# A change to a kernel

A Trainium2 kernel in raw Bass. Each change is traced through the code before it is run; then its result is given, and at the end why.

## The inputs

From the reference program:

~~~python
D_MODEL = 1024
BATCH = 1
SEQ = 256
DEPTH = 1
DEC_BATCH = 8
DEC_SEQ = 8
PAST_LEN = 256
PAGE_SIZE = 128
PLE_DIM = 256
BRANCH_WIDTH = D_MODEL
A_WIDTH = BRANCH_WIDTH
A_GROUPS = 4
A_GROUP_WIDTH = A_WIDTH // A_GROUPS
CHUNK = 128
N_HEADS = 16
HEAD_DIM = BRANCH_WIDTH // N_HEADS
N_KV_HEADS = 4
HEADS_PER_KV = N_HEADS // N_KV_HEADS
CMP_LEN = 32
CMP_STRIDE = 16
CMP_HIDDEN = 256
SEL_LEN = 64
SEL_TOP = 16
SEL_QBLOCK = 64
WINDOW = 512
WIN_QBLOCK = 128
N_BUCKETS = 32
MAX_DISTANCE = 128
N_GROUPS = 4
EXPERTS_PER_GROUP = 8
N_EXPERTS = N_GROUPS * EXPERTS_PER_GROUP
TOP_K = 2
D_EXPERT = 512
MOE_BLOCK = 128
N_KV_SLOTS = 6
N_CACHE_SLOTS = 4
KV_COLS = N_KV_SLOTS * N_KV_HEADS * HEAD_DIM
NSA_GATE_COLS = 3 * N_HEADS
MERGE_GATE_COLS = 2 * D_MODEL
SPLIT_POINTS = (A_WIDTH, 2 * A_WIDTH, 2 * A_WIDTH + BRANCH_WIDTH,
                2 * A_WIDTH + BRANCH_WIDTH + KV_COLS,
                2 * A_WIDTH + BRANCH_WIDTH + KV_COLS + NSA_GATE_COLS)
EPS = 1e-6
NEG = -1e30
~~~

The reference program's inputs, by name, type and shape:

~~~text
x_prompt: float32 [1, 256, 1024]
x_sample: float32 [8, 8, 1024]
cache_kv: float32 [1, 21, 128, 4, 4, 64]
state_win_kv: float32 [1, 8, 256, 2, 4, 64]
page_table: int32 [8, 2]
p_prompt: float32 [1, 1, 256, 256]
p_sample: float32 [1, 8, 8, 256]
rel_bias: float32 [32, 16]
norm_mix: float32 [1, 1024]
w_in: float32 [1, 1024, 6704]
v_norm: float32 [1, 1024]
w_spatial: float32 [1, 4, 128, 128]
b_spatial: float32 [1, 4, 128]
pe_cmp: float32 [1, 2, 32, 64]
w_phi1: float32 [1, 2, 2048, 256]
w_phi2: float32 [1, 2, 256, 64]
w_branch: float32 [1, 2, 1024, 1024]
w_out: float32 [1, 1024, 1024]
norm_ffn: float32 [1, 1024]
w_router_group: float32 [1, 1024, 4]
b_router_group: float32 [1, 4]
w_router_expert: float32 [1, 1024, 32]
b_router_expert: float32 [1, 32]
w_exp_gate: float32 [1, 32, 1024, 512]
w_exp_up: float32 [1, 32, 1024, 512]
w_exp_down: float32 [1, 32, 512, 1024]
norm_ple: float32 [1, 1024]
w_ple_gate: float32 [1, 1024, 1024]
w_ple_proj: float32 [1, 256, 1024]
final_norm: float32 [1024]
~~~

## The kernel

This version passes the check below. Parts that the changes do not touch are left out, as marked.

~~~python
from contextlib import ExitStack
import numpy as np
import concourse.bass as bass
from concourse import mybir
F32 = mybir.dt.float32
I32 = mybir.dt.int32
U32 = mybir.dt.uint32
ALU = mybir.AluOpType
ACT = mybir.ActivationFunctionType
AX = mybir.AxisListType
D = 1024
KT = D // 128
NP, NS, NB = 256, 64, 8
NQ = NS // NB
N = NP + NS
PAST = 256
H, G, HPG, DH = 16, 4, 4, 64
# ... lines 18 to 29 left out
TILES = ((0, 128), (128, 128), (256, 64))
# ... lines 31 to 57 left out
    big = half + (np.log(nf / half) / np.float32(np.log(MAX_DISTANCE / half)) * half).astype(np.int32)
    bucket = np.where(n < half, n, np.minimum(big, BUCKETS - 1))
    hot = np.zeros((BUCKETS + 1, TABN), np.float32)
    hot[bucket, np.arange(TABN)] = dist >= 0
    hot[BUCKETS] = dist < 0
    other = np.where(np.arange(NB)[:, None] == s[None, :] // NQ, 0.0, NEG).astype(np.float32)
    return c, hot, other
def psum_plan():
    jobs = [("cols", 1)]
    jobs += [(("hT", k), 1) for k in range(KT)]
    jobs += [(("kv", 0, 0), 1), ("rs", 1), (("kv", 0, 1), 1), (("kv", 0, 2), 2), ("tab", 1)]
    jobs += [(("kv", c, s), 1 + (s == 2)) for c in (1, 2) for s in range(3)]
    jobs += [("gates", 3), ("ktn", 1)]
    jobs += [(("xt", s, kv), 1) for s in range(NSEQ) for kv in range(2)]
    jobs += [(("h1", kv, hid, half), 1 + (half == 1) + (kv == 1)) for kv in range(2) for hid in range(2) for half in (1, 0)]
    jobs += [(("kc", half), 2) for half in range(2)] + [(("ktp", 0), 1), (("ktp", 1), 1), ("vcs", 1), ("vcp", 1)]
    jobs += [(("q", m), 2) for m in range(KT)]
    jobs += [(("v", 0, 0), 1)] + [(("sc", qt), 2) for qt in range(2)] + [("scs", 1)]
    jobs += [(("pct", 0), 1), (("pct", 1), 1), ("pcts", 1)]
    before, jobs = jobs, []
# ... lines 78 to 83 stand in the diff
            jobs.append((("o", i - 3), 1))
    for b in range(NB + 1):
        if b < NB:
            jobs += [(("ktb", b, 0), 1), (("ktb", b, 1), 1)]
        if b >= 2:
            jobs += [(("ot", b - 2), 2)]
        if b >= 1:
            jobs += [(("pts", b - 1, 0), 2), (("pts", b - 1, 1), 2)]
        if b < NB:
            jobs += [(("ss", b), 1), (("sn", b), 1)]
        if b >= 1:
            jobs += [(("os", b - 1), 1)]
    jobs += [(("ot", NB - 1), 2)]
    attention, jobs = jobs, []
    between = [(("v", c, t), 1 + (t == 2)) for c in range(2) for t in range(3)][1:] + [(("gm", m), 1) for m in range(2 * KT)]
    between += [(("u", m), 1) for m in range(2)]
    jobs += [("ws", 1)] + [(("u", m), 1) for m in (2, 3)] + [("wss", 1)] + [(("u", m), 1) for m in range(4, KT)]
    jobs += [(("mx", m), 2) for m in range(KT)]
    jobs += [(("br", j, m), 1) for j in range(2) for m in range(KT)]
    jobs += [(("ppT", k), 1) for k in range(2)]
    jobs += [(("xo", 0, 0), 1), (("xo", 1, 0), 1), (("xo", 0, 2), 2), (("hT2", 0, 0), 1), (("hT2", 0, 1), 1), (("xo", 1, 2), 2)]
    jobs += [(("router", 0), 1), (("xo", 0, 1), 1), (("hT2", 2, 0), 1), (("hT2", 2, 1), 1), (("router", 2), 1)]
    jobs += [(("xo", 1, 1), 1), (("hT2", 1, 0), 1), (("hT2", 1, 1), 1), (("router", 1), 1)]
    proj = [("rank", 1)] + [(("pp", c, t), 1) for t in range(2) for c in range(2)] + [(("pp", 2), 1)]
    sums = [(("cb", t, c), 1) for t in range(2) for c in range(2)] + [(("cb", 2), 2)]
# ... lines 109 to 120 left out
    assign(jobs, range(8))
# ... lines 122 to 137 left out
def build(nc, x_prompt, x_sample, cache_kv, state_win_kv, page_table, p_prompt, p_sample, rel_bias,
# ... lines 139 to 148 left out
    with ExitStack() as ctx:
# ... lines 150 to 155 left out
        ps = ctx.enter_context(nc.psum_tensor("ps", [128, 8, 512], F32))
# ... lines 157 to 169 left out
        obT = reg_o[:, 0:2560].rearrange("p (m n) -> p m n", m=KT)
# ... lines 171 to 181 left out
        reg_v = sb("reg_v", [128, 12 * DH])
        vcs = reg_v[:, 0:8 * DH].rearrange("p (a d) -> p a d", a=8)
        vcp = reg_v[:, 8 * DH:12 * DH].rearrange("p (a d) -> p a d", a=G)
# ... lines 185 to 189 left out
        obT_flat = obT[:, :, :].rearrange("p m n -> p (m n)")
# ... lines 191 to 215 left out
        kvp = reg_k[:, 1024:3072].rearrange("p (l s n) -> p l s n", l=2, s=2)
# ... lines 217 to 220 left out
        wsT = reg_k[:, 3840:4352].rearrange("p (g n) -> p g n", g=4)
        wssT = reg_k[:, 4352:4608].rearrange("p (g n) -> p g n", g=4)
# ... lines 223 to 240 left out
        p_turned = [early[:, 6144:6656], early[:, 6656:7680]]
        gain_v = reg_kt[:, :]
        pct = reg_pc[:, :].rearrange("p (q g n) -> p q g n", q=2, g=G)
# ... lines 244 to 312 left out
        def filled(eng, job):
            bank, full, _, _ = plan[job]
            eng.wait_ge(bank_full[bank], full)
            return ps[:, bank, :]
        def release(ins, job):
            ins.then_inc(bank_read[plan[job][0]], 1)
        def evacuated(eng, job):
            bank, _, _, read = plan[job]
            eng.wait_ge(bank_read[bank], read)
# ... lines 322 to 337 left out
        def _(sp):
# ... lines 339 to 431 left out
            sp.dma_start(pp_rows[NP:N, :].rearrange("r (c n) -> c r n", c=2), pp_rows_sb[2]).then_inc(pp_out, 16)
# ... lines 433 to 439 left out
            def load_part(part, done, sems):
                sp.wait_ge(done, 1)
                for j in range(2):
                    src = exp_src[j][0, 3].rearrange("(p m) n -> p (m n)", p=128)
                    cols_ = slice(2048 * part, 2048 * part + 2048)
# ... lines 445 to 475 left out
            for t, (t0, rows) in enumerate(TILES):
                sp.dma_start(pp[0:rows, t, :], pp_rows[t0:t0 + rows, :]).then_inc(pp_in, 16)
# ... lines 478 to 488 left out
        def _(pe):
            def begin(job):
                bank, _, read, _ = plan[job]
                if read:
                    pe.wait_ge(bank_read[bank], read)
                return ps[:, bank, :]
            def finish(ins, job):
                ins.then_inc(bank_full[plan[job][0]], 1)
            def x_part(k, t):
                t0, rows = TILES[t]
                out = begin(("hT", k)) if t == 0 else ps[:, plan[("hT", k)][0], :]
                return pe.transpose(out[:, t0:t0 + rows], x[0:rows, t, 128 * k:128 * k + 128], ident[0:rows, 0:rows])
# ... lines 501 to 508 left out
            def turned_tile(t):
                t0, rows = TILES[t]
                for half in range(2):
                    pe.wait_ge(x2_done, 2 * t + half + 1)
                    out = begin(("hT3", t, half))
                    for k in range(4):
                        c0 = 512 * half + 128 * k
                        last = pe.transpose(out[:, rows * k:rows * k + rows], x[0:rows, t, c0:c0 + 128], ident[0:rows, 0:rows])
# ... lines 517 to 523 left out
            def projected_sample():
                out = begin(("pp", 2))
                for k in range(2):
                    for c in range(2):
                        last = pe.matmul(out[64 * c:64 * c + 64, :], pT[:, k, NP:N], w_proj[k][:, 512 * c:512 * c + 512],
# ... lines 529 to 557 left out
            def by_token(job, stationary, w, t, n_k=KT, cols_=slice(0, 512)):
                t0, rows = TILES[t]
                out = begin(job)
                for k in range(n_k):
                    if rows == 64 and n_k == KT:
                        last = two_halves(out, stationary[:, k, t0:t0 + rows], w[:, k, cols_], k)
                    else:
                        last = pe.matmul(out[0:rows, 0:512], stationary[:, k, t0:t0 + rows], w[:, k, cols_],
# ... lines 566 to 589 left out
            for c in range(3):
                w = slots[0][:, 0:4096].rearrange("p (k n) -> p k n", k=8) if c == 0 else chunk_k(("kv", c))
                for s in range(3):
                    out = begin(("kv", c, s))
                    rows = (128, 128, 64)[s]
                    for k in range(KT):
# ... lines 596 to 599 left out
                        if s == 2:
                            last = two_halves(out, hT[:, k, NP:N], w[:, k, :], k)
                        else:
                            last = pe.matmul(out[0:rows, :], hT[:, k, s:NP:2] if c == 0 else hT[:, k, 128 * s:128 * s + 128], w[:, k, :],
                                             start=(k == 0), stop=(k == KT - 1))
                    finish(last, ("kv", c, s))
                    if (c, s) == (0, 0):
# ... lines 607 to 609 left out
                        for t, (t0, n) in enumerate(TILES):
                            pe.matmul(out[:, t0:t0 + n], cst[0:n, K_UP + 127:K_UP + 128].broadcast_to([n, 128]),
# ... lines 612 to 627 left out
            for t, (t0, rows) in enumerate(TILES):
                for k in range(KT):
                    last = pe.matmul(out[0:rows, 48 * t:48 * t + 48], hT[:, k, t0:t0 + rows], wgn[:, k, :],
# ... lines 631 to 677 left out
            for half in range(2):
                out = begin(("kc", half))
                for hid in range(2):
                    last = pe.matmul(out[0:DH, 0:18 * NC], w2[:, 0, hid, :],
# ... lines 682 to 684 left out
            for gp in range(2):
                out = begin(("ktp", gp))
                for s in range(2):
                    for l in range(2):
                        last = pe.transpose(out[:, (2 * s + l) * 128:(2 * s + l) * 128 + 128],
                                            kvp[:, l, s, 128 * gp:128 * gp + 128], ident)
# ... lines 691 to 694 left out
            for job, first, n in (("vcs", 0, 8), ("vcp", 8, 4)):
                out = begin(job)
                for blk in range(n):
                    r = 4 * (first + blk)
                    for hid in range(2):
                        last = pe.matmul(out[:, DH * blk:DH * blk + DH],
# ... lines 701 to 708 left out
            def v_part(n):
                c, t, k = n // 24, n // 8 % 3, n % 8
                t0, rows = TILES[t]
# ... lines 712 to 716 left out
                if t == 2:
                    ins = two_halves(out, hT[:, k, NP:N], w, k)
                else:
                    ins = pe.matmul(out, hT[:, k, t0:t0 + rows], w, start=(k == 0), stop=(k == KT - 1))
# ... lines 721 to 743 left out
            for qt in range(2):
                pe.wait_ge(pc_ready, qt + 1)
                out = begin(("pct", qt))
# ... lines 747 to 749 left out
                finish(last, ("pct", qt))
# ... lines 751 to 761 left out
            def gm_parts(first, count):
                for n in range(first, first + count):
# ... lines 764 to 768 left out
                    c0 = 512 * k + 128 * (m % 4)
                    ins = pe.matmul(ps[:, plan[("gm", m)][0], 0:N], slots[chunk_count(("gm", c))[0]][:, c0:c0 + 128],
# ... lines 771 to 773 left out
            def u_parts(first, count):
                for n in range(first, first + count):
                    m, k = n // 8, n % 8
                    if n == 0:
                        chunk(pe, ("u", 0))
                    if k == 0:
                        begin(("u", m))
                    c0 = 512 * k + 128 * m
                    ins = pe.matmul(ps[:, plan[("u", m)][0], 0:N], slots[chunk_count(("u", 0))[0]][:, c0:c0 + 128],
                                    hT[:, k, :], start=(k == 0), stop=(k == 7))
                    if k == 7:
                        finish(ins, ("u", m))
            evacuated(pe, ("ktp", 0))
            evacuated(pe, ("ktp", 1))
            evacuated(pe, "vcp")
            evacuated(pe, ("pct", 0))
            evacuated(pe, ("pct", 1))
            for i in range(19):
                if i < 16:
                    j, pair, hh, qt, w_ = unit(i)
                    for a in range(2):
# ... lines 795 to 800 stand in the diff
                    v_part(first)
                if 2 <= i <= 17:
                    j, pair, hh, qt, w_ = unit(i - 2)
                    pe.wait_ge(p_ready, i - 1)
                    for n in range(qt + 1):
                        out = begin(("pt", i - 2, n))
                        for part in range(4):
                            c0 = 512 * n + 128 * part
                            last = pe.transpose(out[:, 128 * part:128 * part + 128], p_ring[(i - 2) % 3][:, c0:c0 + 128], ident)
                        finish(last, ("pt", i - 2, n))
                if fill:
                    v_part(first + 1)
                if i >= 3:
                    j, pair, hh, qt, w_ = unit(i - 3)
                    for n in range(qt + 1):
                        evacuated(pe, ("pt", i - 3, n))
                    out = begin(("o", i - 3))
                    n_kt = qt + 1
                    for s in range(2):
# ... lines 820 to 831 stand in the diff
                out = begin(("ot", c))
                finish(pe.transpose(out[0:DH, 0:128], o_rows[c % 2], ident), ("ot", c))
            evacuated(pe, "ktn")
            evacuated(pe, "vcs")
            evacuated(pe, "pcts")
            for b in range(NB + 1):
                if b < NB:
                    pe.wait_ge(keys_in[b % 2], 48 * (b // 2 + 1))
                    for gp in range(2):
                        out = begin(("ktb", b, gp))
                        for s, stage in enumerate((slc_in, win_in)):
                            for l in range(2):
                                last = pe.transpose(out[:, (2 * s + l) * 128:(2 * s + l) * 128 + 128],
                                                    stage[b % 2][:, l, 128 * gp:128 * gp + 128], ident)
                        finish(last, ("ktb", b, gp))
                    gm_parts(16 * b, 4)
                if b >= 2:
                    turn_sample(b - 2)
                if b == NB:
                    u_parts(0, 8)
# ... lines 852 to 877 left out
                if b >= 1:
# ... lines 879 to 887 left out
                    for n, (keys, col, values) in enumerate(parts):
                        for g in range(G):
                            pe.matmul(out[32 * g:32 * g + 32, 0:DH], pts[c % 2][keys, col + 32 * g:col + 32 * g + 32],
                                      values[:, DH * g:DH * g + DH], start=(n == 0), stop=False)
                    for g in range(G):
                        last = pe.matmul(out[32 * g:32 * g + 32, 0:DH], pcts[r:r + 32, c // 4, 32 * g:32 * g + 32],
                                         vcs[r:r + 32, 2 * g + c // 4, :], start=False, stop=True)
                    finish(last, ("os", c))
                if b == NB:
                    u_parts(12, 4)
            turn_sample(NB - 1)
            pe.wait_ge(ws_in_s, 16)
            out = begin("ws")
            for g in range(4):
                last = pe.transpose(out[:, 128 * g:128 * g + 128], ws_in[:, g, :], ident)
            finish(last, "ws")
            for c in range(2):
                w = chunk_k(("u", c))
                for m in range(2 if c == 0 else 0, 4):
                    by_channel(("u", 4 * c + m), w, m, hT)
                if c == 0:
                    evacuated(pe, "ws")
                    out = begin("wss")
                    finish(pe.matmul(out[0:64, 0:256], cst[0:NQ, K_REP:K_REP + 64],
                                     wsT[0:NQ, :, 0:NQ].unsqueeze(2).broadcast_to([NQ, 4, NB, NQ]), start=True, stop=True), "wss")
            evacuated(pe, "wss")
            pe.wait_ge(v_ready, 3)
            for m in range(KT):
# ... lines 916 to 923 stand in the diff
            for j in range(2):
                for c in range(2):
                    w = chunk_k(("br", j, c))
                    for m in range(4):
                        by_channel(("br", j, 4 * c + m), w, m, uT if j == 0 else obT, "mx" if (j, c, m) == (0, 0, 0) else None)
            pe.wait_ge(p_in_s, 32)
            for k in range(2):
                out = begin(("ppT", k))
                for t, (t0, rows) in enumerate(TILES):
                    last = pe.transpose(out[:, t0:t0 + rows], p_in[0:rows, t, 128 * k:128 * k + 128], ident[0:rows, 0:rows])
                finish(last, ("ppT", k))
            def mixed_out(c, t, ks=range(KT)):
                t0, rows = TILES[t]
                w = chunk_k(("xo", c))
                if ks[0] == 0:
                    begin(("xo", c, t))
                out = ps[:, plan[("xo", c, t)][0], :]
                for k in ks:
                    if (c, t) == (0, 0):
                        pe.wait_ge(normed, k + 1)
                    if t == 2:
                        last = two_halves(out, mergedT[:, k, t0:t0 + rows], w[:, k, :], k)
                    else:
                        last = pe.matmul(out, mergedT[:, k, t0:t0 + rows], w[:, k, :], start=(k == 0), stop=(k == KT - 1))
                if ks[-1] == KT - 1:
                    finish(last, ("xo", c, t))
            def turned_half(t, half):
                t0, rows = TILES[t]
                pe.wait_ge(x1_done, 2 * (0, 2, 1)[t] + half + 1)
                out = begin(("hT2", t, half))
                for k in range(4):
                    c0 = 512 * half + 128 * k
                    last = pe.transpose(out[:, rows * k:rows * k + rows], x[0:rows, t, c0:c0 + 128], ident[0:rows, 0:rows])
                finish(last, ("hT2", t, half))
            def routed(t, half):
                t0, rows = TILES[t]
# ... lines 960 to 963 left out
                for k in range(4 * half, 4 * half + 4):
                    last = pe.matmul(out[0:rows, 0:40], hT[:, k, t0:t0 + rows], wr[:, k, :],
# ... lines 966 to 1007 left out
            def gather(bufs, out, s_ready, count, s_done):
# ... lines 1009 to 1013 left out
                for c in range(2):
                    c0 = 512 * c
                    pe.matmul(out[64 * c:64 * c + 64, 0:256], bufs[0:64, 2, :], xn2[0:64, 2, c0:c0 + 256], start=False, stop=True)
                    last = pe.matmul(ps[64 * c:64 * c + 64, 6, 256:512], bufs[64:128, 2, :], xn2[64:128, 2, c0 + 256:c0 + 512],
# ... lines 1018 to 1024 left out
            def turn_sel(i, bank):
                pe.wait_ge(selw_ready, i + 1)
                for t, (t0, rows) in enumerate(TILES):
                    last = pe.transpose(ps[:, bank, t0:t0 + rows], selw[0:rows, t, :], ident[0:rows, 0:rows])
                last.then_inc(sel_turned, 1)
            def gate_up(w_gate, w_up, xb, out, halfway=None):
                ws_ = [w.rearrange("p (k n) -> p k n", k=8) for w in (w_gate, w_up)]
                for k in range(KT):
                    for part in range(2):
                        last = pe.matmul(out[64 * part:64 * part + 64, :], xb[:, k, :], ws_[part][:, k, :],
# ... lines 1035 to 1179 left out
        def _(act):
# ... lines 1181 to 1207 left out
            for k in range(1, KT, 2):
                src = filled(act, ("hT", k))
                release(act.activation(hT[:, k, :], src[:, 0:N], ACT.Copy, scale=cols[:, k:k + 1]), ("hT", k))
# ... lines 1211 to 1214 left out
            release(act.activation(kvc[:, :, :, 1, :], src.rearrange("p (s g d) -> p s g d", s=2, g=G), ACT.Copy, scale=rtok[:, 1:2]), ("kv", 0, 1))
            for c in (1, 2):
                src = filled(act, ("kv", c, 1))
                release(act.activation(kvp[:, 1, c - 1, :], src, ACT.Copy, scale=stat[:, 0, 3, 1:2]), ("kv", c, 1))
            src = filled(act, "gates")
            for t, (t0, n) in enumerate(TILES):
                release(act.activation(gates[0:n, t, :], src[0:n, 48 * t:48 * t + 48], ACT.Sigmoid, scale=stat[0:n, 0, 3, t:t + 1]), "gates")
            for s in range(NSEQ):
                src = filled(act, ("xt", s, 1))
                release(act.activation(xt[:, 1, :, s:s + 3 * NSEQ + 1:NSEQ, :], src.rearrange("p (g c j) -> p j g c", g=G, j=8), ACT.Copy), ("xt", s, 1))
# ... lines 1225 to 1243 left out
            release(act.activation(kT[1].rearrange("p s n -> p (s n)"), src, ACT.Copy), ("ktp", 1))
            act.wait_ge(qs_zero, 1)
            for m in range(KT):
                src = filled(act, ("q", m))
                g, hh = m // 2, 2 * (m % 2) + 1
                base = 64 * (g % 2)
                act.activation(qT[base:base + 64, 4 * (g // 2) + hh, :], src[64:128, 0:N], ACT.Copy, scale=0.125)
                release(act.activation(qs[base:base + 64, :, g, hh * NQ:hh * NQ + NQ],
                                       src[64:128, NP:N].rearrange("p (b t) -> p b t", b=NB), ACT.Copy, scale=0.125), ("q", m))
            def copy_v(n):
# ... lines 1254 to 1256 left out
                if t == 2:
                    for half in range(2):
                        c0 = 512 * c + 256 * half
                        release(act.activation(v[t][0:64, c0:c0 + 256], src[64 * half:64 * half + 64, 0:256], ACT.Copy), ("v", c, t))
                else:
                    release(act.activation(v[t][0:rows, 512 * c:512 * c + 512], src[0:rows, :], ACT.Copy), ("v", c, t))
            for n in range(3):
                act.wait_ge(csub, n + 1)
                if n < 2:
                    c = 7 if n == 0 else NC
                    act.activation(scm[:, :, 0:c], scm[:, :, 0:c], ACT.Exp).then_inc(cexp, 1)
                else:
                    act.activation(scm[:, 0:NB, :], scm[:, 0:NB, :], ACT.Exp).then_inc(cexp, 1)
            copy_v(0)
            copy_v(1)
            def copy_gm(m):
                src = filled(act, ("gm", m))
                release(act.activation(gmT[m // KT][:, m % KT, :], src[:, 0:N], ACT.Copy), ("gm", m))
            for i in range(18):
                if i < 16:
                    w_, o = 128 * (i % 2 + 1), 48 + 16 * (i % 3)
                    for a in range(2):
                        evacuated(act, ("s", i, a))
                        for s in range(2):
                            n = 2 * a + s
                            p_ = p_ring[i % 3][:, w_ * n:w_ * n + w_]
# ... lines 1283 to 1288 stand in the diff
                        if i >= 4:
                            filled(act, ("o", i - 4))
                        release(act.activation(p_turned[i % 2][:, 512 * n:512 * n + 512], src, ACT.Copy), ("pt", i - 2, n))
                if i in (4, 8, 12):
                    copy_v(i // 4 + 1)
            copy_v(5)
            evacuated(act, ("s", 15, 1))
            for b in range(NB + 1):
                if b < NB:
                    src = filled(act, ("ktb", b, 1))
                    if b >= 2:
                        filled(act, ("ss", b - 2))
                    release(act.activation(ktb[b % 2][:, 1].rearrange("p s l t -> p (s l t)"), src, ACT.Copy), ("ktb", b, 1))
                if b >= 1:
                    src = filled(act, ("pts", b - 1, 0))
                    if b >= 3:
                        filled(act, ("os", b - 3))
                    else:
                        filled(act, ("o", 15))
                    release(act.activation(pts[(b - 1) % 2][:, 0:256], src[:, 0:256], ACT.Copy), ("pts", b - 1, 0))
                    release(act.activation(pts[(b - 1) % 2][0:64, 256:384], src[0:64, 256:384], ACT.Copy), ("pts", b - 1, 0))
# ... lines 1310 to 1339 left out
            def copy_turned(t, half):
                t0, rows = TILES[t]
                src = filled(act, ("hT2", t, half))
                release(act.activation(hT[:, 4 * half:4 * half + 4, t0:t0 + rows],
                                       src[:, 0:4 * rows].rearrange("p (k n) -> p k n", k=4), ACT.Copy), ("hT2", t, half))
# ... lines 1345 to 1347 left out
            for k in range(2):
                src = filled(act, ("ppT", k))
                release(act.activation(pT[:, k, :], src[:, 0:N], ACT.Copy), ("ppT", k))
# ... lines 1351 to 1353 left out
            for c in range(2):
                src = filled(act, ("xo", c, 2))
                release(act.activation(xo_half[:, c, :], src[64:128, 0:256], ACT.Copy), ("xo", c, 2))
# ... lines 1357 to 1363 left out
            act.activation(xn2[:, 1, :].rearrange("p (m q) -> p m q", m=KT), x[:, 1, :].rearrange("p (q m) -> p m q", m=KT),
                           ACT.Copy, scale=stat[:, 2, 3, 1:2]).then_inc(xn_act, 1)
            def copy_projected(c, t):
                src = filled(act, ("pp", c, t))
                release(act.activation(pp_rows_sb[t][:, 512 * c:512 * c + 512], src, ACT.Copy), ("pp", c, t))
# ... lines 1369 to 1377 left out
            def activated(i, par, last_one=False):
# ... lines 1379 to 1381 left out
                if not last_one:
                    act.wait_ge(gathered, e + 2)
                    act.activation(xg, ps[:, 1 - par, :], ACT.Copy).then_inc(xg_ready, 1)
            def result(i, par, first=False):
# ... lines 1386 to 1388 left out
                act.activation(ye[par], ps[:, 4 + par, :], ACT.Copy).then_inc(ye_ready, 1)
            def rows_back_to_x(t):
                rms = stat[:, 2, 2, t:t + 1]
                if t == 0:
                    act.wait_ge(rms_ready, 4)
                    act.wait_ge(down_done, 2)
                    link(act.activation(stat[64:128, 2, 2, 2:3], stat[0:64, 2, 2, 2:3], ACT.Copy))
                if t < 2:
                    c, m = (2, 4) if t == 0 else (1, 8)
                    act.activation(x[:, t, :].rearrange("p (q c m) -> p c m q", c=c, m=m), xn2[:, t, :].rearrange("p (c m q) -> p c m q", c=c, m=m),
                                   ACT.Copy, scale=rms).then_inc(x1_back, 1)
                    return
                for r in range(2):
                    half = slice(64 * r, 64 * r + 64)
                    act.activation(x[0:64, 2, :].rearrange("p (q c m) -> p c m q", c=2, m=4)[:, :, 2 * r:2 * r + 2, :],
                                   xn2[half, 2, :].rearrange("p (c m q) -> p c m q", c=2, m=4)[:, :, 2 * r:2 * r + 2, :],
                                   ACT.Copy, scale=rms[half]).then_inc(x1_back, 1)
            act.sem_inc(ye_ready, 2)
            act.wait_ge(gathered, 1)
            act.activation(xg, ps[:, 0, :], ACT.Copy).then_inc(xg_ready, 1)
            copy_projected(1, 1)
            src = filled(act, ("pp", 2))
            release(act.activation(pp_rows_sb[2], src, ACT.Copy), ("pp", 2))
# ... lines 1412 to 1432 left out
            act.activation(ye[1], ps[:, 5, :], ACT.Copy).then_inc(ye_ready, 1)
            act.wait_ge(ranked, 1)
            most = act.value_load(route[:, :].bitcast(I32)[0:1, 1019:1020], min_val=0, max_val=N)
            with act.If(most > SLOTS):
                act.wait_ge(combined, 2)
                act.sem_inc(ov["ye"], 1)
                with act.Fori(0, NE) as e:
                    for blk in range(EXTRA):
                        n = e * EXTRA + blk + 1
                        act.wait_ge(ov["gathered"], n)
                        act.activation(xg, ps[:, 4, :], ACT.Copy).then_inc(ov["xg"], 1)
# ... lines 1444 to 1447 left out
                        act.activation(ye[0], ps[:, 5, :], ACT.Copy).then_inc(ov["ye"], 1)
# ... lines 1449 to 1456 left out
            def copy_x2(t):
                t0, rows = TILES[t]
                src = filled(act, ("hT3", t, 1))
                for k in range(4):
                    ins = act.activation(hT[:, 4 + k, t0:t0 + rows], src[:, rows * k:rows * k + rows], ACT.Copy, scale=cols[:, 20 + k:21 + k])
# ... lines 1462 to 1464 left out
            release(act.activation(cb_half, src[64:128, :], ACT.Copy), ("cb", 2))
# ... lines 1466 to 1474 left out
            for t in range(3):
                rows = TILES[t][1]
                rs = stat[0:rows, 3, 3, t:t + 1]
                for c in range(2):
                    src = filled(act, ("pg", c, t))
                    if t == 2:
                        for half in range(2):
                            c0 = 512 * c + 256 * half
                            release(act.activation(pgate[0:64, t, c0:c0 + 256], src[64 * half:64 * half + 64, 0:256], ACT.Sigmoid,
# ... lines 1484 to 1492 left out
        def _(dve):
# ... lines 1494 to 1498 left out
            def rstd(n, squared=None, count=None, ts=slice(0, 3)):
                dve.wait_ge(sq_done, squared or 3 * (n + 1))
                dve.tensor_scalar(stat[:, n, 1, ts], stat[:, n, 0, ts], 1.0 / D, EPS, ALU.mult, ALU.add).then_inc(var_ready, 1)
# ... lines 1502 to 1523 left out
            for c in range(3):
# ... lines 1525 to 1527 left out
                else:
                    release(dve.tensor_scalar(kvp[:, 0, c - 1, :], src, stat[:, 0, 3, 0:1], None, ALU.mult), ("kv", c, 0))
                src = filled(dve, ("kv", c, 2))
                for half in range(2):
                    c0, part = 512 * c + 256 * half, slice(64 * half, 64 * half + 64)
                    release(dve.tensor_scalar(kvs[0:64, c0:c0 + 256], src[part, 0:256], rtok[part, 2:3], None, ALU.mult), ("kv", c, 2))
# ... lines 1534 to 1569 left out
            src = filled(dve, "vcp")
            release(dve.tensor_copy(vcp[:, :, :].rearrange("p a d -> p (a d)"), src[:, 0:256]), "vcp")
            dve.memset(qs.rearrange("p b g n -> p (b g n)"), 0.0).then_inc(qs_zero, 1)
            dve.wait_ge(qs_zero, 1)
            for m in range(KT):
                src = filled(dve, ("q", m))
                g, hh = m // 2, 2 * (m % 2)
                base = 64 * (g % 2)
                dve.tensor_scalar(qT[base:base + 64, 4 * (g // 2) + hh, :], src[0:64, 0:N], 0.125, None, ALU.mult)
                release(dve.tensor_scalar(qs[base:base + 64, :, g, hh * NQ:hh * NQ + NQ],
                                          src[0:64, NP:N].rearrange("p (b t) -> p b t", b=NB), 0.125, None, ALU.mult), ("q", m))
# ... lines 1581 to 1584 left out
            for qt in range(2):
# ... lines 1586 to 1589 left out
                for par in range(2):
                    out = scm.rearrange("p (g r h) c -> p g r h c", g=2, r=2)[:, :, par, :, 0:n]
                    bias = tz.rearrange("p (g r h) e -> p g r h e", g=2, r=2)[:, :, par, :, e0:e0 + 16 * n - 15:16]
                    release(dve.tensor_tensor(out, src[:, par, :, :, 0:n], bias, ALU.add), job)
# ... lines 1594 to 1598 left out
                link(dve.tensor_reduce(small[:, 32:48], sc_, AX.X, ALU.add))
# ... lines 1600 to 1609 left out
            release(dve.tensor_tensor(sc_, src, bias, ALU.add), "scs")
# ... lines 1611 to 1614 left out
            link(dve.tensor_reduce(small[:, 32:40], sc_, AX.X, ALU.add))
# ... lines 1616 to 1623 left out
            dve.tensor_tensor(bn, bn, bs[:, PAST:PAST + NQ].unsqueeze(1).broadcast_to([128, NB * NB, NQ]), ALU.add).then_inc(bsn_ready, 1)
            dve.wait_ge(bsn_ready, 1)
            for qt in range(2):
                src = filled(dve, ("pct", qt))
                release(dve.tensor_copy(pct[:, qt].rearrange("p g n -> p (g n)"), src), ("pct", qt))
# ... lines 1629 to 1641 left out
            for i in range(20):
                if i < 16:
                    j, qt = i // 2, i % 2
                    w_, o = 128 * (qt + 1), 48 + 16 * (i % 3)
                    if i >= 3:
                        filled(dve, ("pt", i - 3, (i - 3) % 2))
                    for a in range(2):
                        src = filled(dve, ("s", i, a))
                        h = 8 * (j // 4) + 4 * a + j % 4
                        for s in range(2):
                            n = 2 * a + s
                            last = dve.tensor_tensor_reduce(out=p_ring[i % 3][:, w_ * n:w_ * n + w_], in0=src[:, w_ * s:w_ * s + w_],
                                                            in1=tz[:, h, 128 - 128 * qt:128 - 128 * qt + w_], scale=-1.0, scalar=3e38,
                                                            op0=ALU.add, op1=ALU.min, accum_out=small[:, o + n:o + n + 1])
                        release(last, ("s", i, a))
                if 1 <= i <= 16:
                    j, qt = (i - 1) // 2, (i - 1) % 2
                    w_, o, h = 128 * (qt + 1), 48 + 16 * ((i - 1) % 3), 8 * (j // 4) + j % 4
                    dve.wait_ge(exp_done, i)
                    link(dve.reciprocal(small[:, o + 8:o + 12], small[:, o + 4:o + 8]))
                    gate = gates[:, qt, 16:48].rearrange("p (s h) -> p h s", s=2)[:, h:h + 5:4, :]
                    factor = small[:, o + 8:o + 12]
                    link(dve.tensor_tensor(factor.rearrange("p (a s) -> p a s", a=2), factor.rearrange("p (a s) -> p a s", a=2), gate, ALU.mult))
                    rows = p_ring[(i - 1) % 3][:, 0:4 * w_].rearrange("p (n w) -> p n w", n=4)
                    dve.tensor_tensor(rows, rows, factor.unsqueeze(2).broadcast_to([128, 4, w_]), ALU.mult).then_inc(p_ready, 1)
# ... lines 1667 to 1673 stand in the diff
                    release(dve.tensor_copy(obT[64 * par:64 * par + 64, :, NP + NQ * c:NP + NQ * c + NQ].rearrange("p (a h) t -> p a h t", a=2),
                                            src[:, :, par]), ("ot", c))
            for b in range(NB + 1):
                if b < NB:
                    src = filled(dve, ("ktb", b, 0))
                    if b >= 2:
                        filled(dve, ("ss", b - 2))
                    release(dve.tensor_copy(ktb[b % 2][:, 0].rearrange("p s l t -> p (s l t)"), src), ("ktb", b, 0))
                if b >= 2:
                    place_sample(b - 2)
                if b >= 1:
                    c = b - 1
                    src = filled(dve, ("pts", c, 1))
                    filled(dve, ("os", b - 3) if b >= 3 else ("o", 15))
                    release(dve.tensor_copy(pts[c % 2][:, 384:640], src[:, 0:256]), ("pts", c, 1))
                    release(dve.tensor_copy(pts[c % 2][0:64, 640:768], src[0:64, 256:384]), ("pts", c, 1))
                if b < NB:
                    src = filled(dve, ("ss", b))
                    buf = s_ring[b % 2].rearrange("p (s n) -> p s n", s=2)
                    bias = bs[:, 0:PAST].rearrange("p (t l) -> p l t", l=2).unsqueeze(1).broadcast_to([128, 2, 2, 128])
                    release(dve.tensor_tensor(buf[:, :, 0:256].rearrange("p s (l t) -> p s l t", l=2),
                                              src.rearrange("p (s l t) -> p s l t", s=2, l=2), bias, ALU.add), ("ss", b))
                    src = filled(dve, ("sn", b))
                    release(dve.tensor_tensor(buf[:, :, 256:320], src[:, 0:128].rearrange("p (s t) -> p s t", s=2),
                                              bsn[:, b, :].unsqueeze(1).broadcast_to([128, 2, 64]), ALU.add), ("sn", b))
                    evacuated(dve, ("ss", b))
                    evacuated(dve, ("sn", b))
                    maxima(b % 2, b, buf)
                    weighted(16 + b, b % 2, buf, gsamp[:, b, 1:3], 320)
                if b >= 1:
                    c = b - 1
                    src = filled(dve, ("os", c))
                    release(dve.tensor_copy(o_rows[c % 2], src[:, 0:DH]), ("os", c))
            place_sample(NB - 1)
            filled(dve, ("os", NB - 1))
            dve.memset(reg_pc[:, 768:1024], 0.0).then_inc(blank, 1)
            src = filled(dve, "ws")
# ... lines 1711 to 1716 stand in the diff
            dve.tensor_copy(bmix[:, :, 128:256], bmix[:, :, 0:128]).then_inc(bmix_ready, 1)
            dve.tensor_copy(bmix[:, :, 256:320].rearrange("p g (b t) -> p g b t", b=NB),
                            bmix[:, :, 0:NQ].unsqueeze(2).broadcast_to([128, 4, NB, NQ])).then_inc(bmix_ready, 1)
            rstd(1)
            dve.wait_ge(gain_v_in, 16)
            for t, (_, rows) in enumerate(TILES):
                dve.scalar_tensor_tensor(out=v[t][0:rows, :], in0=v[t][0:rows, :], scalar=stat[0:rows, 1, 3, t:t + 1],
                                         in1=gain_v[0:rows, :], op0=ALU.mult, op1=ALU.mult).then_inc(v_ready, 1)
            dve.wait_ge(bmix_ready, 2)
            for m in range(KT):
                src = filled(dve, ("mx", m))
                job = ("mx", m)
                ins = dve.tensor_tensor(mix_tmp, src[:, 0:N], bmix[:, m // 2, :], ALU.add)
                release(ins, job)
                bank, _, read, _ = plan[job]
                dve.wait_ge(bank_read[bank], read + 1)
                evacuated(dve, ("u", m))
                release(dve.tensor_tensor(uT[:, m, :], uT[:, m, :], mix_tmp, ALU.mult), job)
                evacuated(dve, job)
            for m in range(KT):
                src = filled(dve, ("br", 0, m))
                dve.wait_ge(gm_ready, 1)
                release(dve.tensor_tensor(mergedT[:, m, :], src[:, 0:N], gmT[0][:, m, :], ALU.mult), ("br", 0, m))
            for m in range(KT):
# ... lines 1741 to 1745 left out
                dve.tensor_tensor(mergedT[:, m, :], mergedT[:, m, :], gmT[1][:, m, :], ALU.add).then_inc(normed, 1)
# ... lines 1747 to 1751 left out
            def add_half(t, c):
                src = filled(dve, ("xo", c, t))
                if t < 2:
                    xs = x[:, t, 512 * c:512 * c + 512]
                    release(dve.tensor_tensor(xs, xs, src, ALU.add), ("xo", c, t))
# ... lines 1757 to 1760 left out
                release(dve.tensor_tensor(xs, xs, src[0:64, 0:256], ALU.add), ("xo", c, 2))
                evacuated(dve, ("xo", c, 2))
                xs = x[0:64, 2, 512 * c + 256:512 * c + 512]
                dve.tensor_tensor(xs, xs, xo_half[:, c, :], ALU.add).then_inc(x1_done, 1)
            def copy_turned(t, half):
                t0, rows = TILES[t]
                src = filled(dve, ("hT2", t, half))
                release(dve.tensor_copy(hT[:, 4 * half:4 * half + 4, t0:t0 + rows],
# ... lines 1769 to 1785 left out
            def choose(tiles, ts):
                n = len(tiles)
                for t in tiles:
                    rows = TILES[t][1]
                    src = filled(dve, ("router", t))
                    release(dve.scalar_tensor_tensor(out=logits[0:rows, t, :], in0=src[0:rows, 0:40],
                                                     scalar=stat[0:rows, 2, 3, t:t + 1], in1=biasr[0:rows, :],
                                                     op0=ALU.mult, op1=ALU.add), ("router", t))
# ... lines 1794 to 1807 left out
                link(dve.tensor_reduce(se8[:, ts, :], prod[:, ts, :].rearrange("p t (g j) -> p t j g", g=4), AX.X, ALU.add))
# ... lines 1809 to 1813 left out
                link(dve.scalar_tensor_tensor(out=e12[:, :, ts], in0=gf[:, ts].unsqueeze(1).broadcast_to([128, 2, n]),
                                              scalar=float(EPG), in1=i12[:, :, ts], op0=ALU.mult, op1=ALU.add))
# ... lines 1816 to 1821 left out
                return dve.tensor_tensor(aa[:, ts, :], a12[:, 0, ts, :], a12[:, 1, ts, :], ALU.add)
# ... lines 1823 to 1838 left out
            dve.tensor_tensor(route[:, 920:952], aa[:, 0, :], aa[:, 2, :], ALU.add).then_inc(assigned, 1)
# ... lines 1840 to 1855 left out
            def add_rows():
                return dve.tensor_tensor(xg[:, 256:512], xg[:, 256:512], ps[:, 6, 256:512], ALU.add)
# ... lines 1858 to 1868 left out
            for k, a_ in enumerate((a1, a2)):
                link(dve.tensor_tensor(tmp, a_, ranks, ALU.mult))
                link(dve.tensor_reduce(rank12[:, 3 * k:3 * k + 3], tmp, AX.X, ALU.add))
            dve.wait_ge(choice_exps, 1)
            link(dve.tensor_reduce(den, lg4, AX.X, ALU.add))
            link(dve.reciprocal(pg, den))
            dve.wait_ge(choice_exps, 2)
            link(dve.tensor_scalar(den, dl, 1.0, None, ALU.add))
# ... lines 1877 to 1879 left out
            for k, (e_, a_) in enumerate(((e1, a1), (e2, a2))):
# ... lines 1881 to 1886 left out
                link(dve.tensor_scalar(i1, rk, -float(SLOTS + 1), 0.0, ALU.add, ALU.max))
                link(dve.scalar_tensor_tensor(out=dest_more[:, 3 * k:3 * k + 3], in0=e_, scalar=float(MORE), in1=i1, op0=ALU.mult, op1=ALU.add))
# ... lines 1889 to 1896 left out
            def slot_rows():
                dve.wait_ge(slots_summed, 1)
                dve.tensor_scalar(slot_row[:, :].bitcast(U32), ps[:, 5, 0:NE], cst[:, K_HALF:K_HALF + 1], None, ALU.add).then_inc(ranked, 1)
            def weigh_slots(n):
# ... lines 1901 to 1903 left out
                link(dve.tensor_tensor(we, we, we1, ALU.add))
# ... lines 1905 to 1943 left out
            def main_rows(t):
# ... lines 1945 to 1947 left out
                for k in range(2):
                    dve.scalar_tensor_tensor(out=x[0:rows, t, :], in0=gath[k][t][0:rows, :], scalar=w_main[0:rows, 3 * k + t:3 * k + t + 1],
                                             in1=x[0:rows, t, :], op0=ALU.mult, op1=ALU.add).then_inc(x_main, 1)
                    dve.wait_ge(x_main, 2 * t + k + 1)
            def add_sums(t):
                for c in range(2):
                    xs = x[:, t, 512 * c:512 * c + 512]
                    src = filled(dve, ("cb", t, c))
                    release(dve.tensor_tensor(xs, xs, src, ALU.add), ("cb", t, c))
                    evacuated(dve, ("cb", t, c))
                    dve.sem_inc(x2_done, 1)
            def add_sample_sums():
                xs = x[0:64, 2, 0:512]
                src = filled(dve, ("cb", 2))
                release(dve.tensor_tensor(xs, xs, src[0:64, :], ALU.add), ("cb", 2))
# ... lines 1963 to 1966 left out
                dve.tensor_tensor(xs, xs, cb_half, ALU.add).then_inc(x2_done, 1)
            def copy_x2(t):
                t0, rows = TILES[t]
                src = filled(dve, ("hT3", t, 0))
                release(dve.tensor_tensor(hT[:, 0:4, t0:t0 + rows], src[:, 0:4 * rows].rearrange("p (k n) -> p k n", k=4),
# ... lines 1972 to 1981 left out
            with dve.Else():
# ... lines 1983 to 2000 left out
                for t, (_, rows) in enumerate(TILES):
                    for k in range(2):
                        dve.scalar_tensor_tensor(out=x[0:rows, t, :], in0=gath[k][t][0:rows, :],
                                                 scalar=w_more[0:rows, 3 * k + t:3 * k + t + 1],
                                                 in1=x[0:rows, t, :], op0=ALU.mult, op1=ALU.add).then_inc(ov["added"], 1)
# ... lines 2006 to 2016 left out
            for t, (_, rows) in enumerate(TILES):
                for c in range(2):
                    part = pgate[0:rows, t, 512 * c:512 * c + 512]
                    xs = x[0:rows, t, 512 * c:512 * c + 512]
                    evacuated(dve, ("pg", c, t))
                    link(dve.tensor_tensor(part, part, pp[0:rows, t, 512 * c:512 * c + 512], ALU.mult))
                    dve.tensor_tensor(xs, xs, part, ALU.add).then_inc(y_done, 1)
                dve.wait_ge(sq_done, 13 + t)
                dve.tensor_scalar(stat[:, 4, 1, t:t + 1], stat[:, 4, 0, t:t + 1], 1.0 / D, EPS, ALU.mult, ALU.add).then_inc(var_ready, 1)
# ... lines 2026 to 2030 left out
        def _(pool):
# ... lines 2032 to 2045 left out
            for l in range(2):
                pool.dma_start(rows[:, l, 0:512].rearrange("t (a d) -> t a d", d=DH),
                               kvc[:, :, :, l, :].rearrange("p s g d -> p (s g) d")).then_inc(kv_out, 16)
            pool.dma_start(kv_rows_prompt.rearrange("a b (l t) s g d -> (a b t) l (s g d)", l=2)[:, :, 512:1024], kvp[:, :, 0, :]).then_inc(kv_out, 16)
            pool.dma_start(win_prompt.rearrange("a b (l t) s g d -> (a b t) l (s g d)", l=2), kvp[:, :, 1, :]).then_inc(kv_out, 16)
# ... lines 2051 to 2063 left out
            filled(pool, "vcp")
            for b in range(NB):
# ... lines 2066 to 2071 left out
                for part, sems in ((0, keys_in), (1, values_in)):
                    if b >= 2:
                        filled(pool, ("ktb", b - 2, 1) if part == 0 else ("os", b - 2))
                    cols_ = slice(256 * part, 256 * part + 256)
                    for half in range(2):
                        pool.dma_start(slc_in[b % 2][64 * half:64 * half + 64, :, cols_].rearrange("p l (a d) -> p l a d", d=DH),
                                       page_rows(b, half)[:, :, 8 + 4 * part:12 + 4 * part, :]).then_inc(sems[b % 2], 16)
# ... lines 2079 to 2114 left out
            for t, (t0, rows) in enumerate(TILES):
                if t == 1:
                    pool.wait_ge(combined, 1)
                for k in range(2):
                    pool.dma_start(gath[k][t][0:rows, :], y_rows[N * k + t0:N * k + t0 + rows, :]).then_inc(rows_back[t], 16)
# ... lines 2120 to 2151 left out
_OUTS = [('y_prompt', (1, NP, D)), ('y_sample', (NB, NQ, D)), ('kv_rows_prompt', (1, 1, NP, 4, G, DH)),
         ('kv_rows_sample', (1, NB, NQ, 4, G, DH)), ('win_prompt', (1, 1, NP, 2, G, DH)),
         ('win_sample', (1, NB, PAST, 2, G, DH)), ('chunk_v_sample', (1, NB, NQ, D))]
# ... lines 2155 to 2169 left out
~~~

## The check

Each version is built for the chip and then run in the instruction-level simulator with its race detector on. The run must end, and the outputs must be finite and agree with the reference within bounds. A version can fail by a data race, a semaphore race, a deadlock, NaN or inf, wrong values, a read of memory that it has not written, or a refusal by the build. The simulator fills memory that was never written with NaN and refuses most reads of bytes that still belong to an earlier tile. The race detector takes semaphore waits and drains, with what follows from them, as order. Queue order serves between TensorE's matmuls and transposes, except in the row-tile case below; on another engine it does not order a compute instruction's write after an earlier compute instruction's read, whatever the distance. It also counts as data races, when nothing orders them, two engines on one PSUM bank and 32-partition quadrant, reads included; two matmuls from different row tiles of one tiling mode into one bank and quadrant; and two Pool instructions in which different Q7 cores both read or both write the same 16 partitions, the cores being counted from each operand's start partition. A wait on an engine's compute instruction covers its earlier compute instructions. Most reads of SBUF or PSUM bytes last written under another tensor's name are refused, padding included.

## Change 1, to the kernel above

~~~diff
--- before.py
+++ after.py
@@ -78,6 +78,8 @@
     for i in range(19):
         if i < 16:
             jobs += [(("s", i, a), 1) for a in range(2)]
+        if i < 2:
+            jobs += [(("oc", 2 * i + n), 1) for n in range(2)]
         if 2 <= i <= 17:
             jobs += [(("pt", i - 2, n), 1) for n in range(1 + i % 2)]
         if i >= 3:
@@ -795,6 +797,17 @@
                         out, half = begin(("s", i, a)), slice(64 * a, 64 * a + 64)
                         finish(pe.matmul(out[:, 0:2 * w_], qT[half, j, 128 * qt:128 * qt + 128], kT[pair][half, :, 0:w_],
                                          start=True, stop=True), ("s", i, a))
+                if i < 2:
+                    for n in (2 * i, 2 * i + 1):
+                        out = begin(("oc", n))
+                        for part in range(2):
+                            j = 2 * n + part
+                            hh = j % 4
+                            for a in range(2):
+                                g = 2 * (j // 4) + a
+                                last = pe.matmul(out[64 * a:64 * a + 64, 256 * part:256 * part + 256], vcp[32 * hh:32 * hh + 32, g, :],
+                                                 pct[32 * hh:32 * hh + 32, :, g, :], start=True, stop=True)
+                        finish(last, ("oc", n))
                 fill = 2 if i < 14 or i in (16, 17) else 0
                 first = 16 + 2 * i if i < 14 else 44 + 2 * (i - 16)
                 if fill:
@@ -820,12 +833,8 @@
                         for kt in range(n_kt):
                             for a in range(2):
                                 g, c0 = 2 * pair + a, 128 * ((2 * a + s) * n_kt + kt)
-                                pe.matmul(out[64 * a:64 * a + 64, 0:128], kvp[:, kt, s, 256 + DH * g:256 + DH * g + DH],
-                                          p_turned[qt][:, c0:c0 + 128], start=(s == 0 and kt == 0), stop=False)
-                    for a in range(2):
-                        g = 2 * pair + a
-                        last = pe.matmul(out[64 * a:64 * a + 64, 0:128], vcp[32 * hh:32 * hh + 32, g, :],
-                                         pct[32 * hh:32 * hh + 32, qt, g, :], start=False, stop=True)
+                                last = pe.matmul(out[64 * a:64 * a + 64, 0:128], kvp[:, kt, s, 256 + DH * g:256 + DH * g + DH],
+                                                 p_turned[qt][:, c0:c0 + 128], start=(s == 0 and kt == 0), stop=(s == 1 and kt == n_kt - 1))
                     finish(last, ("o", i - 3))
             def turn_sample(c):
                 evacuated(pe, ("os", c))
@@ -916,8 +925,8 @@
                 out = begin(("mx", m))
                 g = m // 2
                 for t, (t0, rows) in enumerate(TILES):
-                    rhs = wsT[:, g, :] if t < 2 else wssT[0:64, g, :]
-                    last = pe.matmul(out[:, t0:t0 + rows], v[t][0:rows, 128 * m:128 * m + 128], rhs, start=True, stop=True)
+                    rhs = wsT[:, g, :] if t < 2 else wssT[:, g, :]
+                    last = pe.matmul(out[:, t0:t0 + rows], v[t][:, 128 * m:128 * m + 128], rhs, start=True, stop=True)
                 finish(last, ("mx", m))
             for b in range(NB):
                 evacuated(pe, ("ot", b))
@@ -1283,6 +1292,10 @@
                             last = act.activation(p_, p_, ACT.Exp, scale=-1.0, bias=small[:, o + n:o + n + 1],
                                                   accum_out=small[:, o + 4 + n:o + 5 + n])
                     last.then_inc(exp_done, 1)
+                if i < 2:
+                    for n in (2 * i, 2 * i + 1):
+                        src = filled(act, ("oc", n))
+                        release(act.activation(obT[:, 2 * n:2 * n + 2, 0:NP], src.rearrange("p (j q) -> p j q", j=2), ACT.Copy), ("oc", n))
                 if i >= 2:
                     for n in range(i % 2 + 1):
                         src = filled(act, ("pt", i - 2, n))
@@ -1667,7 +1680,9 @@
                 if i >= 4:
                     j, qt = (i - 4) // 2, (i - 4) % 2
                     src = filled(dve, ("o", i - 4))
-                    release(dve.tensor_copy(obT[:, j, 128 * qt:128 * qt + 128], src[:, 0:128]), ("o", i - 4))
+                    evacuated(dve, ("oc", j // 2))
+                    out = obT[:, j, 128 * qt:128 * qt + 128]
+                    release(dve.tensor_tensor(out, src[:, 0:128], out, ALU.add), ("o", i - 4))
             def place_sample(c):
                 src = filled(dve, ("ot", c))[0:64, 0:128].rearrange("p (a r h t) -> p a r h t", a=2, r=2, h=4)
                 for par in range(2):
@@ -1711,6 +1726,8 @@
             release(dve.tensor_tensor(wsT, src.rearrange("p (g n) -> p g n", g=4),
                                       upper.unsqueeze(1).broadcast_to([128, 4, 128]), ALU.mult), "ws")
             src = filled(dve, "wss")
+            dve.memset(wssT[64:128], 0.0)
+            dve.memset(v[2][64:128, :], 0.0)
             release(dve.tensor_tensor(wssT[0:64], src[0:64, 0:256].rearrange("p (g n) -> p g n", g=4),
                                       cst[0:64, K_BLK:K_BLK + 64].unsqueeze(1).broadcast_to([64, 4, 64]), ALU.mult), "wss")
             dve.wait_ge(bmix_in, 16)
~~~

### Trace

1. The diff, hunk by hunk.
- Plan: four new PSUM jobs `("oc", 0..3)` with one release each, placed after the `("s", i, a)` jobs for i = 0, 1.
- PE, new block: four matmuls per `("oc", n)`, `vcp[32*hh:32*hh+32, g, :]` against `pct[32*hh:32*hh+32, :, g, :]`, into `out[64*a:64*a+64, 256*part:256*part+256]`.
- PE, `("o", i-3)`: the two closing `vcp`/`pct` matmuls go; `stop` and `last` move to the `kvp` matmuls.
- PE, `("mx", m)`: for t = 2 the operands become `wssT[:, g, :]` and `v[2][:, ...]`, 128 partitions in place of 64.
- ACT: copies each `("oc", n)` bank into `obT[:, 2n:2n+2, 0:NP]` and releases it.
- DVE: the copy of `("o", i-4)` becomes an in-place add onto `obT`, after `evacuated(dve, ("oc", j // 2))`.
- DVE: memsets of `wssT[64:128]` and `v[2][64:128, :]` ahead of the `"wss"` multiply.

2. Shapes of the oc matmuls. The stationary operand is [32, 64], the moving operand is [32, 2, 128] = 256 columns, the output is [64, 256] fp32. Two parts fill columns 0:256 and 256:512, exactly one 2 KiB bank. Both operands start at partition `32*hh`. The output starts at 0 or 64. Operands are SBUF in and PSUM out, which TensorE allows.

3. The oc loop by hand, one bank per n.
- n = 0, part 0: j = 0, hh = 0, operands on partitions 0:32; a = 0 writes partitions 0:64, a = 1 writes 64:128, columns 0:256.
- n = 0, part 1: j = 1, hh = 1, operands on 32:64; a = 0 writes 0:64, a = 1 writes 64:128, columns 256:512.
- n = 1: j = 2, 3, operands on 64:96 then 96:128.
- n = 2: j = 4, 5, hh = 0, 1, g = 2, 3.
- n = 3: j = 6, 7, hh = 2, 3, g = 2, 3.

4. Do two row tiles write one bank and quadrant? The Trainium skill, "TensorE: Matmul & The Clock Gate", states that the row of the tile position follows the start partition of `lhsT`/`rhs` in SBUF. In `("oc", 0)` the first matmul has row tile 0 and the third has row tile 32. Both have K = 32 and M = 64, so the tiling mode is the same. Both write partitions 0:64, quadrants 0 and 1, of the bank `plan[("oc", 0)][0]`. The columns differ, 0:256 against 256:512.

5. Does anything order them? `begin` runs once per n, before the `part` loop. `finish(last, ("oc", n))` puts the one increment on the fourth matmul. Between part 0 and part 1 there is no wait and no drain, only queue order, and the check excludes queue order across row tiles. The Trainium skill, "PSUM — Partial Sum Buffer", says that different row tiles cannot access one bank at the same time, that software has to synchronise them, and that a different address in the same bank and quadrant still collides. The disjoint columns therefore do not close the suspicion. The pair is unordered in every schedule, first at i = 0, n = 0, part 1, a = 0, and again in each of the other three jobs.

6. Why the removed block differed. It issued, per `("o", i-3)` bank, two matmuls with a single `hh`, one row tile, on different output halves. The `kvp` matmuls before it use all 128 rows, another tiling mode. The new grouping is what brings two values of `hh` into one bank.

7. Written-bits in the oc banks. Every matmul has `start=True, stop=True` and nothing accumulates. A later start clears bits only; the data of part 0 stays readable by ACT. All 128 × 512 elements are written before `finish`.

8. Inputs of the oc matmuls. `evacuated(pe, "vcp")`, `evacuated(pe, ("pct", 0))` and `evacuated(pe, ("pct", 1))` stand before `for i in range(19)`. These cover DVE's copies into `vcp` and both halves of `pct`. The reads are now earlier than before. The later `dve.memset(reg_pc[:, 768:1024], 0.0)` follows `filled(dve, ("os", NB - 1))`, a wait on a later PE instruction, which covers them.

9. The shortened o group. For qt = 0, n_kt = 1: s = 0 starts both halves, s = 1 stops both. For qt = 1 the order is (0,0), (0,1), (1,0), (1,1) in (s, kt), start on the first and stop on the last. The two halves lie in different quadrants. `last` is the final matmul. The removed block held no wait.

10. ACT copy and DVE add. `src.rearrange("p (j q) -> p j q", j=2)` is [128, 2, 256]; j is `part`, and q is (qt, token) as in `pct`. That lands on `obT[:, 2n+part, 128*qt + token]`. DVE at i = 4 has j = 0, qt = 0 and waits on `("oc", 0)`; at i = 12 j = 4 and `("oc", 2)`; at i = 19 j = 7, qt = 1 and `("oc", 3)`. The add has one PSUM input and one SBUF input, and `evacuated` orders it behind ACT's release. One release per job matches the count 1 in the plan.

11. Earlier users of the `obT` bytes. ACT now writes `obT` at i = 0, 1, earlier than DVE did at i = 4. `obT_flat` is aliased in lines that are left out, so no finding is drawn.

12. Deadlock over banks. ACT at i = 0 waits on `evacuated(act, ("s", 0, a))`, then `filled(act, ("oc", 0))`. PE issues s(0), oc 0, oc 1, s(1), oc 2, oc 3, the same order as the plan. ACT releases oc jobs without needing any later PE job. The bank assignment itself is in left-out lines; the printed order shows no cycle.

13. The mx change. For t = 2 K becomes 128, with rows 64:128 zero on both sides, so the product is unchanged. The output is [128, 64] and `wssT[:, g, :]` is [128, 64]. PE waits `evacuated(pe, "wss")`; that release sits on the DVE instruction after both memsets, and a wait covers earlier instructions of the engine. The memsets follow `filled(dve, "wss")`, which covers earlier PE reads of those `reg_k` bytes. The partition count and aliases of `v[2]` are in left-out lines.

14. Weighing. Shapes, counts, accumulation flags and values trace clean in steps 2 and 7 to 13, and no printed line gives the build cause to refuse. The fault of steps 4 and 5 is certain on every schedule and is met at the first trip of the attention loop, long before the mx section. The forecast is a PSUM bank conflict between matmuls of row tiles 0 and 32 in `("oc", 0)`, reported as a data race.

Verdict before the run: it fails with a data race (chance of passing: 6 in 100).

### Result

The version failed with a data race.

~~~text
PsumBankConflict: PSUM bank conflict (core 0): PE WRITE(ps) and the earlier PE WRITE(ps) both use PSUM bank 2, partitions 0-31, and nothing orders them: the earlier instruction is PE instruction #600 and engine PE is only synchronized with PE instructions through #592. PSUM collision: two Tensor Engine matmuls from different row tiles (stationary operands at SBUF partitions 0 and 32, tiling mode 32x64) write the same PSUM bank quadrant (partitions 0-63 and 0-63) without ordering. The PE array runs different row tiles of one tiling mode concurrently; on trn2 this is NRT error 1004 (PSUM_COLLISION) at 4 or more fp32 columns per matmul and silently wrong sums at 1-2 columns.
Prior Instruction I-1246 :  PE Matmult wait:S[bank_read2]>=11 out=[dt.float32@ps_set+1024:[[4096, 64], [1, 256]]] in=[dt.float32@reg_pc_set:[[1024, 32], [512, 2], [1, 128]], dt.float32@reg_v_set+512:[[768, 32], [1, 64]]] start_tensor_calc=True stop_tensor_calc=True tile_size=(32, 64) tile_position=(0, 0) 
Current Instruction I-1248 :  PE Matmult out=[dt.float32@ps_set+1280:[[4096, 64], [1, 256]]] in=[dt.float32@reg_pc_set+32768:[[1024, 32], [512, 2], [1, 128]], dt.float32@reg_v_set+25088:[[768, 32], [1, 64]]] start_tensor_calc=True stop_tensor_calc=True tile_size=(32, 64) tile_position=(32, 0) 
~~~

## Trying a fix

Steps 4 and 5 found this: I-1246 and I-1248 are the a = 0 matmuls of parts 0 and 1 of ("oc", 0), in bank 2, at row tiles 0 and 32. A repair must give each bank one hh. Pairing j = n with n + 4 does so; ACT's destination and DVE's wait must follow.

~~~diff
--- before.py
+++ after.py
@@ -802,5 +802,5 @@
                         out = begin(("oc", n))
                         for part in range(2):
-                            j = 2 * n + part
+                            j = n + 4 * part
                             hh = j % 4
                             for a in range(2):
@@ -1296,5 +1296,5 @@
                     for n in (2 * i, 2 * i + 1):
                         src = filled(act, ("oc", n))
-                        release(act.activation(obT[:, 2 * n:2 * n + 2, 0:NP], src.rearrange("p (j q) -> p j q", j=2), ACT.Copy), ("oc", n))
+                        release(act.activation(obT[:, n:KT:4, 0:NP], src.rearrange("p (j q) -> p j q", j=2), ACT.Copy), ("oc", n))
                 if i >= 2:
                     for n in range(i % 2 + 1):
@@ -1681,5 +1681,5 @@
                     j, qt = (i - 4) // 2, (i - 4) % 2
                     src = filled(dve, ("o", i - 4))
-                    evacuated(dve, ("oc", j // 2))
+                    evacuated(dve, ("oc", j % 4))
                     out = obT[:, j, 128 * qt:128 * qt + 128]
                     release(dve.tensor_tensor(out, src[:, 0:128], out, ALU.add), ("o", i - 4))
~~~

Each oc job now uses hh = n for all four matmuls, so one row tile writes its bank; reuse of a bank still waits in begin. The slice n:KT:4 names blocks n and n + 4, matching the two column halves, and j % 4 names the job that wrote block j. Job and release counts stay the same. The remaining risk is aliases of obT or the size of v[2], both on left-out lines. Chance of passing: 88 in 100.

The patched version passed the check.

The run confirms the regrouping in the simulator; the patched version was not run on a chip. The patch cures the fault: it adds no wait and keeps the whole change, with the same four jobs and releases. "A repair must give each bank one hh" is too strong: a wait on part 0's completion before part 1 would also order the writes. The forecast's doubts about `obT` aliases and `v[2]` rested on left-out lines.

## Why change 1 failed

The deciding rule stands in the message and in the Trainium skill, "PSUM — Partial Sum Buffer": different row tiles of one tiling mode may not write one bank and quadrant at once, disjoint columns included. In the first kernel these `vcp`/`pct` matmuls were safe because each `("o", i - 3)` bank saw one `hh`. A chip would be harmed too (not run): that page reports error 1004 from 4 fp32 columns, and these write 256.

The trace in hindsight. Steps 4 and 5 decided the case and hold; step 6 holds too and points to the repair. Steps 11, 12 and 13 rested on left-out lines: the `obT_flat` aliases, the bank assignment, and the shape and aliases of `v[2]`. The patched version keeps the plan, the ACT writes to `obT` at i = 0, 1 and the mx memsets, so these doubts are settled for the simulator only. The trace named no second fault, and the run showed none.

To carry over. When small-K matmuls are regrouped so that several share one PSUM bank, list each matmul's operand start partition and output quadrants. Two row tiles of one tiling mode that write one bank and quadrant need a wait or an explicit drain between them, or separate banks or quadrants, even with disjoint columns.
